# A change to a kernel

A Trainium2 kernel in raw Bass. Each change is traced through the code before it is run; then its result is given, and at the end why.

## The inputs

From the reference program:

~~~python
D_MODEL = 1024
BATCH = 1
SEQ = 1024
DEPTH = 1
RWKV_HEADS = 8
RWKV_HEAD_DIM = 64
RWKV_DIM = RWKV_HEADS * RWKV_HEAD_DIM
DECAY_LORA = 64
ICLR_LORA = 64
GATE_LORA = 128
RWKV_GN_EPS = 64e-5
FOX_HEADS = 8
FOX_HEAD_DIM = 64
FOX_DIM = FOX_HEADS * FOX_HEAD_DIM
Q_BLOCK = 128
SSM_HEADS = 16
SSM_HEAD_DIM = 64
SSM_DIM = SSM_HEADS * SSM_HEAD_DIM
SSM_GROUPS = 2
SSM_STATE = 128
CONV_WIDTH = 4
SSD_CHUNK = 128
SSM_CONV_DIM = SSM_DIM + 2 * SSM_GROUPS * SSM_STATE
NORM_EPS = 1e-5
N_BRANCHES = 3
RWKV_COLS = 3 * RWKV_DIM + DECAY_LORA + ICLR_LORA + GATE_LORA
FOX_COLS = 3 * FOX_DIM + FOX_HEADS
SSM_COLS = SSM_DIM + SSM_CONV_DIM + SSM_HEADS
GATE_COLS = N_BRANCHES * D_MODEL
OFF_FOX = RWKV_COLS
OFF_SSM = OFF_FOX + FOX_COLS
OFF_GATE = OFF_SSM + SSM_COLS
IN_COLS = OFF_GATE + GATE_COLS
N_EXPERTS = 32
N_EXPERT_GROUPS = 4
EXPERTS_PER_GROUP = N_EXPERTS // N_EXPERT_GROUPS
TOP_K = 2
D_EXPERT = 512
DISPATCH_BLOCK = 128
DEEPNORM_ALPHA = (2 * DEPTH) ** 0.25
~~~

The reference program's inputs, by name, type and shape:

~~~text
x: float32 [1, 1024, 1024]
w_in: float32 [1, 1024, 8984]
rwkv_mu: float32 [1, 1792]
rwkv_w0: float32 [1, 512]
rwkv_w_up: float32 [1, 64, 512]
rwkv_a0: float32 [1, 512]
rwkv_a_up: float32 [1, 64, 512]
rwkv_g_up: float32 [1, 128, 512]
rwkv_k_k: float32 [1, 512]
rwkv_k_a: float32 [1, 512]
rwkv_r_k: float32 [1, 512]
rwkv_gn_g: float32 [1, 512]
rwkv_gn_b: float32 [1, 512]
fox_f_bias: float32 [1, 8]
ssm_conv_w: float32 [1, 4, 1536]
ssm_conv_b: float32 [1, 1536]
ssm_dt_bias: float32 [1, 16]
ssm_a_log: float32 [1, 16]
ssm_d: float32 [1, 16]
ssm_norm_g: float32 [1, 1024]
gate_bias: float32 [1, 3, 1024]
w_br_rwkv: float32 [1, 512, 1024]
w_br_fox: float32 [1, 512, 1024]
w_br_ssm: float32 [1, 1024, 1024]
w_out: float32 [1, 1024, 1024]
ln1_g: float32 [1, 1024]
ln1_b: float32 [1, 1024]
router_w: float32 [1024, 32]
router_bias: float32 [32]
exp_w_gate: float32 [1, 32, 1024, 512]
exp_w_up: float32 [1, 32, 1024, 512]
exp_w_down: float32 [1, 32, 512, 1024]
ln2_g: float32 [1, 1024]
ln2_b: float32 [1, 1024]
~~~

## The kernel

This version passes the check below. Parts that the changes do not touch are left out, as marked.

~~~python
from contextlib import ExitStack
import numpy as np
import concourse.bass as bass
from concourse import mybir
F32 = mybir.dt.float32
F32R = mybir.dt.float32r
BF16 = mybir.dt.bfloat16
I32 = mybir.dt.int32
U32 = mybir.dt.uint32
ALU = mybir.AluOpType
ACT = mybir.ActivationFunctionType
AX = mybir.AxisListType
P = 128
D = 1024
T = 1024
KD = D // P
NT = T // P
HALF = 512
RH, HD = 8, 64
RT = RH * HD // P
FH = 8
SH, SG, SN = 16, 2, 128
ST = SH * HD // P
NCONV = 12
TAPS = 4
E, EG, EPG = 32, 4, 8
DE = 512
FF = DE // P
# ... lines 29 to 35 left out
T_R, T_K, T_V, T_WA, T_G = 0, 4, 8, 12, 13
T_FQ, T_FK = 14, 18
T_Z, T_XBC = 22, 30
T_GATE = 42
N_TILES = 66
GATES_IN_SI = [3 * KD - 2, 3 * KD - 1]
# ... lines 42 to 77 left out
class Chain:
    def __init__(self, eng, sem, per_round=0):
        self.eng, self.sem, self.n, self.base, self.per_round = eng, sem, 0, 0, per_round
# ... lines 81 to 86 left out
        self.eng.wait_ge(self.sem, self.base + self.n)
# ... lines 88 to 93 stand in the diff
        return self
# ... lines 95 to 101 stand in the diff
    def ps(self, name, shape, dt=F32):
        return self.ctx.enter_context(self.nc.psum_tensor(f"{self.stage}_ps_{name}", shape, dt))
    def sem(self, name):
# ... lines 105 to 111 stand in the diff
def col(k, name, i=0):
    return k.cols[:, bass.ds(i + COLS[name], 1)]
def mat(k, name, n=P, at=0):
    m, at = (k.rwkv_mats, at - RWKV_MATS) if MATS[name] >= RWKV_MATS else (k.mats, at)
    return m[:, MATS[name] + at:MATS[name] + at + n]
# ... lines 117 to 124 left out
    for half in halves:
        at = slice(half * HALF, (half + 1) * HALF)
# ... lines 127 to 139 left out
        self.loaded, self.rounded, self.ready, self.stood = (s.sem(n) for n in (
            "w_loaded", "w_rounded", "w_ready", "w_stood"))
        self.used = used
# ... lines 143 to 146 left out
    def load(self, eng, k, t, tile):
        eng.wait_ge(self.ready, t + 1)
        eng.dma_start(self.full[:, :, :], k.w_tiles[bass.ds(tile, 1)].rearrange("a p k c -> (a p) k c")
                      ).then_inc(self.loaded, 16)
# ... lines 151 to 163 left out
        self.loaded, self.rounded, self.ready, self.stood = (s.sem(n) for n in (
            "w_loaded", "w_rounded", "w_ready", "w_stood"))
        self.used = used
# ... lines 167 to 170 left out
    def load(self, eng, k, t, j, tile):
        n = 2 * t + j
        if n >= 1:
            eng.wait_ge(self.ready, n)
        eng.dma_start(self.full[:, :, :], k.w_tiles[tile][:, j * self.HK:(j + 1) * self.HK, :]).then_inc(self.loaded, 16)
# ... lines 176 to 180 left out
        at = slice(j * self.HK, (j + 1) * self.HK)
# ... lines 182 to 191 left out
        self.loaded, self.rounded, self.ready, self.stood = (s.sem(n) for n in (
            "w_loaded", "w_rounded", "w_ready", "w_stood"))
        self.used = used
# ... lines 195 to 198 left out
    def load(self, eng, k, u, tile, j):
        eng.wait_ge(self.ready, u)
        eng.dma_start(self.full[:, :, :], k.w_tiles[bass.ds(tile, 1), :, j * self.HK:(j + 1) * self.HK, :].rearrange(
            "a p k c -> (a p) k c")).then_inc(self.loaded, 16)
# ... lines 203 to 210 left out
        ps = [s.ps(f"t{b}", [P, KD, P]) for b in range(N_PS)]
        w, warm = s.sb("w", [P, KD, P]), s.sb("warm", [P, 1])
        ident_in, consts_in, warmed = (s.sem(n) for n in ("ident_in", "consts_in", "warmed"))
        w_in, w_rounded, w_stood, w_ready = (s.sem(n) for n in ("w_in", "w_rounded", "w_stood", "w_ready"))
# ... lines 215 to 242 left out
                        last = nc.tensor.transpose(ps[t % N_PS][:, c, :], xs[t][:, c * P:(c + 1) * P], mat(k, "ident"))
# ... lines 244 to 259 left out
BLK = 32
PER_HEAD = P // BLK
def rwkv_inputs(nc, k):
    with Space(nc, "ri") as s:
# ... lines 264 to 270 left out
        tok = k.slab[:, 4:7, :].rearrange("p a (n t) -> p a n t", t=P)
# ... lines 272 to 275 left out
        ps_a, ps_b = s.ps("a", [P, 2, HALF]), s.ps("b", [P, 2, HALF])
# ... lines 277 to 293 left out
        tiles = [T_WA, T_G] + [t + i for i in range(RT) for t in (T_K, T_R)] + [T_V + i for i in range(RT)]
        V_AT = 2 + 2 * RT
# ... lines 296 to 298 left out
        def flat(ps):
            return ps[:, :, :].rearrange("p a b -> p (a b)")
# ... lines 301 to 306 left out
        with s.block() as block:
            @block.sync
            def _(sp):
# ... lines 310 to 325 left out
                def load(t, j):
                    w.load(sp, k, t, j, tiles[t])
# ... lines 328 to 351 left out
                load(V_AT + 2, 0)
                store_pairs(last, 0)
                store_pairs(last, 1)
# ... lines 355 to 363 stand in the diff
                load(V_AT + 3, 1)
                def store_bonus(i):
                    sp.wait_ge(bonus_ready, i + 1)
# ... lines 367 to 374 stand in the diff
                sp.wait_ge(inv_turned, 2)
                for g in range(2):
                    sp.dma_start(k.blocks_d[2, g * P:(g + 1) * P, :], flat_blocks(inv_t, g)).then_inc(inv_out, 16)
# ... lines 378 to 385 stand in the diff
            @block.gpsimd
            def _(pool):
                for t in range(1, len(tiles)):
# ... lines 389 to 427 left out
                        last = nc.tensor.transpose(by_chunk(out)[:, c, :], src(c), mat(k, "ident"))
# ... lines 429 to 524 left out
            def _(act):
# ... lines 526 to 623 left out
                def keep_ahead(n, ps, to):
                    act.wait_ge(projected, GATE_AT + n + 1)
                    nc.scalar.activation(to, flat(ps), ACT.Sigmoid, bias=col(k, "gate_bias", ahead[n])).then_inc(ahead_kept, 1)
# ... lines 627 to 634 stand in the diff
                tt, stt, ts = v.tensor_tensor, v.scalar_tensor_tensor, v.tensor_scalar
                then = Chain(dve, link)
                mu = k.cols[:, COLS["mu"]:COLS["mu"] + T_G + 1]
# ... lines 638 to 710 left out
def rwkv_chunks(nc, k):
    with Space(nc, "rc") as s:
# ... lines 713 to 715 left out
        tok = [k.room[:, 0:3, :].rearrange("p a t -> p (a t)").rearrange("p (b n t) -> p b n t", b=2, n=3)[:, b] for b in range(2)]
        gate = k.room[:, KD + 1, :]
# ... lines 718 to 723 left out
        state = [states[:, b * RT * HD:(b + 1) * RT * HD].rearrange("p (t d) -> p t d", t=RT) for b in range(2)]
        ps_m = [s.ps(f"m{n}", [P, HALF]) for n in range(2)]
        ps_g = s.ps("g", [P, 2, HALF])
        ps_l = [s.ps(f"l{n}", [P, HALF]) for n in range(2)]
        ps_p, ps_y = s.ps("p", [P, HALF]), s.ps("y", [P, HALF])
        loaded, x_in = ([s.sem(f"{n}{b}") for b in range(2)] for n in ("loaded", "x_in"))
        prod, masked = ([s.sem(f"{n}{o}") for o in range(2)] for n in ("prod", "masked"))
        used, gate_kept, gate_out = (s.sem(n) for n in ("used", "gate_kept", "gate_out"))
        w = UnitWeights(s, used, k)
        (z5_done, z5_copied, x5_done, x5_copied, z6_done, z6_copied, x6_done, x6_copied) = (s.sem(n) for n in (
# ... lines 734 to 740 stand in the diff
            return ps_l[n][:, :].rearrange("p (a h t) -> p a h t", a=2, h=RH)
# ... lines 742 to 756 left out
        with s.block() as block:
# ... lines 758 to 789 left out
            def _(pe):
# ... lines 791 to 855 left out
                def through(back, n):
# ... lines 857 to 871 left out
                    for t in range(RT):
                        pair = []
# ... lines 874 to 879 left out
                        elif n == 1:
                            for h, o, q, cols in pair:
                                last = strips(ps_y, cols, xt[b][:, h, :], p1[:, h, :], True, True)
# ... lines 883 to 891 stand in the diff
                            at = slice(t * P, (t + 1) * P)
                            for h, o, q, cols in pair:
                                mm(ps_y[q, at], state[b][:, t, :], ar[b][:, t, o, P:2 * P], start=True, stop=False)
# ... lines 895 to 925 left out
            def _(dve):
# ... lines 927 to 932 left out
                def step(front, back):
                    if front is not None:
# ... lines 935 to 937 left out
                        for n, out in ((0, ab), (1, ak)):
                            for m in range(2):
                                for o in range(2):
                                    dve.wait_ge(prod[o], 4 * c + 2 * n + m + 1)
                                    h = 4 * m + o
                                    tt(out[b][:, h:h + 3:2, :], ps_m[o][:, :].rearrange("p (h t) -> p h t", h=2), masks, ALU.mult
                                       ).then_inc(masked[o], 1)
# ... lines 945 to 951 stand in the diff
            def _(pool):
                for b in range(2):
                    for t in (x, xt):
                        nc.gpsimd.memset(t[b][:, :, :], 0.0).then_inc(zeroed[b], 1)
# ... lines 956 to 1018 left out
def rwkv_merge(nc, k):
    with Space(nc, "ro") as s:
# ... lines 1021 to 1027 left out
        gate = [k.room[:, KD + b, :] for b in range(2)]
        w = k.merged[:, KD - 1, :].rearrange("p (a c) -> p a c", a=KD)
        w_in, w_rounded, w_stood, w_ready = (s.sem(n) for n in ("w_in", "w_rounded", "w_stood", "w_ready"))
        ps_m = [s.ps(f"m{b}", [P, 2, HALF]) for b in range(2)]
# ... lines 1032 to 1034 left out
        up_loaded, gate_loaded = ([s.sem(f"{n}{b}") for b in range(2)] for n in ("up_loaded", "gate_loaded"))
        (bonus_loaded, summed, centered, sq_ready, squares_summed, gate_done, eps_set, log_ready, sd_ready, gated, last, o_rounded,
# ... lines 1037 to 1042 stand in the diff
            for h in range(2):
                m = nc.tensor.matmul(out[:, h, :], lhs, rhs[:, h * HALF:(h + 1) * HALF], start=True, stop=True)
            return m
        with s.block() as block:
            @block.sync
            def _(sp):
# ... lines 1049 to 1070 left out
                sp.wait_ge(w_ready, 1)
                sp.dma_start(w[:, :, :], k.w_tiles[T_FQ]).then_inc(w_in, 16)
                for i in range(KD):
# ... lines 1074 to 1079 stand in the diff
                sp.wait_ge(stored, 16 * (KD - 1))
# ... lines 1081 to 1095 left out
            def _(pe):
# ... lines 1097 to 1124 left out
                for i in range(KD):
# ... lines 1126 to 1130 left out
                    for half in range(2):
                        q = slice(half * HALF, (half + 1) * HALF)
                        for c in range(RT):
                            if i == 0 and half == 0:
# ... lines 1135 to 1140 stand in the diff
                act.wait_ge(eps_set, 1)
                def round_o(i):
                    act.wait_ge(gated, i + 1)
# ... lines 1144 to 1168 left out
            def _(dve):
# ... lines 1170 to 1181 left out
                for i in range(RT):
# ... lines 1183 to 1193 left out
                    nc.vector.tensor_tensor(k.rwkv_oT[:, i, :], yn[:, :], flat(ps_g), ALU.mult).then_inc(gated, 1)
# ... lines 1195 to 1206 stand in the diff
    with Space(nc, "fp") as s:
        w_v = k.mixer_oT.rearrange("p a (b c) -> p (a b) c", c=HALF)
# ... lines 1209 to 1219 left out
        ps = [s.ps(f"t{b}", [P, 2, HALF]) for b in range(2)]
# ... lines 1221 to 1226 left out
        rounded, v_ready, small_ready, cums_stored, stood = (s.sem(n) for n in (
            "rounded", "v_ready", "small_ready", "cums_stored", "stood"))
# ... lines 1229 to 1350 left out
                v.tensor_copy(last_row[:, :], mat(k, "ident")[:, P - 1:P].to_broadcast([P, P])).then_inc(row_ready, 1)
# ... lines 1352 to 1390 left out
def fox_attend(nc, k):
    with Space(nc, "fa") as s:
        PAIRS, LONG, QW = NT // 2, NT // 2, 32
# ... lines 1394 to 1405 left out
        gate = w[:, :, :].rearrange("p a c -> p (a c)")
        gate_done, gate_kept, gate_out = (s.sem(n) for n in ("gate_done", "gate_kept", "gate_out"))
        w_in, w_rounded, w_stood, w_ready = (s.sem(n) for n in ("w_in", "w_rounded", "w_stood", "w_ready"))
# ... lines 1409 to 1433 left out
                def load(h, b):
                    def part(n, at):
                        return k.fox_qk[n, bass.ds(at, 1)].rearrange("o d s -> (o d) s")
                    for to, src in ((q_both[b][0:HD, :], part(0, h)), (q_both[b][HD:P, :], part(1, h)),
                                    (k_high[b][0:HD, :], part(0, h + FH)), (k_high[b][HD:P, :], part(0, h + FH)),
                                    (q_high[b][0:HD, :], part(0, h)), (k_low[b][0:HD, :], part(1, h + FH)),
                                    (q_high[b][HD:HD + 2, :], k.fox_c[:, bass.ds(h, 1)].rearrange("n o s -> (n o) s")),
                                    (k_low[b][HD + 2:HD + 4, :], k.fox_c[:, bass.ds(h, 1)].rearrange("n o s -> (n o) s"))):
                        sp.dma_start(to.bitcast(F32), src).then_inc(loaded[b], 16)
# ... lines 1443 to 1477 left out
                        t = nc.tensor.transpose(ps_u[:, j, :], p_short[:, j * P:(j + 1) * P], mat(k, "ident"))
# ... lines 1479 to 1484 left out
                        t = nc.tensor.transpose(ps_t[:, j, :], p_long[:, j * P:(j + 1) * P], mat(k, "ident"))
# ... lines 1486 to 1489 left out
                        t = nc.tensor.transpose(ps_t[:, j, :], p_long[:, j * P:(j + 1) * P], mat(k, "ident"))
# ... lines 1491 to 1528 left out
                        m = nc.tensor.transpose(ps_t[:, (i % 2) * 4 + t, :], o[:, i, t * P:(t + 1) * P], mat(k, "ident"))
# ... lines 1530 to 1593 left out
                v.tensor_copy(eye[:, :], mat(k, "ident")).then_inc(consts, 1)
                v.tensor_scalar(far[:, :], mat(k, "before"), NEG, None, ALU.mult).then_inc(consts, 1)
# ... lines 1596 to 1636 left out
def ssm_inputs(nc, k):
    with Space(nc, "si") as s:
# ... lines 1639 to 1642 left out
        ps = [s.ps(f"t{b}", [P, 2, HALF]) for b in range(2)]
        ps_t = s.ps("turn", [P, NT, P])
        projected, copied, convolved, silu_done, kept, turned, turn_copied = (s.sem(n) for n in (
# ... lines 1646 to 1651 stand in the diff
            with eng.Fori(0, ST // 2) as i:
                for b in range(2):
                    body(2 * i + b, b, True)
            for t in range(ST, NCONV):
                body(t, t % 2, t < n_turned)
        with s.block() as block:
# ... lines 1658 to 1664 stand in the diff
                w.load(sp, k, NCONV + 2, T_Z)
# ... lines 1666 to 1672 left out
                        m = nc.tensor.transpose(ps_t[:, c, :], out[b][:, c * P:(c + 1) * P], mat(k, "ident"))
# ... lines 1674 to 1721 left out
            def _(pool):
# ... lines 1723 to 1737 left out
                pool.wait_ge(w.ready, NCONV + 4)
                pool.wait_ge(kept, NCONV + 2)
            @block.vector
            def _(dve):
# ... lines 1742 to 1747 stand in the diff
                    link = Chain(dve, last)
                    link.base = t * 3
                    dve.wait_ge(copied, t + 3)
                    dve.wait_ge(silu_done, t + 1)
# ... lines 1752 to 1775 left out
def ssm_mix(nc, k):
    PAIRS, PER = SH // 2, ST // SG
    with Space(nc, "sm") as s:
        lm = [k.mixer_oT[:, b, :].rearrange("p (c t) -> p c t", t=P) for b in range(2)]
        grow = k.mixer_oT[:, 2, :]
# ... lines 1781 to 1785 left out
        ps_z = k.ps_z
        ahead_kept, ahead_out = s.sem("ahead_kept"), s.sem("ahead_out")
        ps_y, ps_f, ps_d = (s.ps(n, [P, NT, P]) for n in ("y", "f", "d"))
        lm_in = [s.sem(f"lm_in{b}") for b in range(2)]
        (grow_in, cb_done, cb_masked, xd_ready, starts_ready, least_ready, l_ready, m_ready, d_done, st_ready, carried_done,
         carried_grown, diag_done, y_taken, grow_added, z_done, silu_done, gated, squared, acc_added, summed, root_done,
         inv_done, normed, eps_set, link_s) = (s.sem(n) for n in (
             "grow_in", "cb_done", "cb_masked", "xd_ready", "starts_ready", "least_ready", "l_ready", "m_ready", "d_done", "st_ready",
# ... lines 1794 to 1799 stand in the diff
            return p[:, :, :].rearrange("p a b -> p (a b)")
        def adds_before(i):
            return i // PER * (PER - 2) + max(0, min(i % PER, PER - 1) - 1)
        with s.block() as block:
# ... lines 1804 to 1908 left out
            def _(act):
# ... lines 1910 to 1916 left out
                def silu(i):
# ... lines 1918 to 1924 stand in the diff
                        else:
                            act.wait_ge(summed, i // PER)
                    else:
                        act.wait_ge(ahead_out, 16)
                    nc.scalar.activation(zs[:, :], flat(ps_z), ACT.Silu).then_inc(silu_done, 1)
                def square(i):
                    act.wait_ge(gated, i + 1)
                    if i == PER:
                        act.wait_ge(normed, PER)
                    to = acc if i % PER == 0 else zs
                    nc.scalar.activation(to[:, :], y(i), ACT.Square).then_inc(squared, 1)
# ... lines 1936 to 1945 left out
                act.dma_start(k.gates_d[GATES_IN_SI[1]], zs[:, :]).then_inc(ahead_out, 16)
# ... lines 1947 to 1962 stand in the diff
                def add(i):
                    if i % PER in (1, 2):
                        pool.wait_ge(squared, i + 1)
                        if i % PER == 2:
                            pool.wait_ge(acc_added, adds_before(i))
# ... lines 1968 to 1970 left out
                for i in range(PAIRS):
                    if i >= 1:
                        add(i - 1)
# ... lines 1974 to 1979 stand in the diff
# ... lines 1980 to 2021 left out
                def take(i):
                    dve.wait_ge(diag_done, i + 1)
                    v.scalar_tensor_tensor(y(i), y(i), col(k, "ssm_d", i), flat(ps_y), ALU.mult, ALU.add).then_inc(y_taken, 1)
                    dve.wait_ge(y_taken, i + 1)
                    dve.wait_ge(carried_grown, i + 1)
                    v.tensor_tensor(y(i)[:, P:T], y(i)[:, P:T], grow[:, P:T], ALU.add).then_inc(grow_added, 1)
                def gate(i):
# ... lines 2029 to 2038 stand in the diff
# ... lines 2039 to 2043 left out
                for i in range(PAIRS):
# ... lines 2045 to 2063 stand in the diff
        w_b = s.sb("w_b", [P, RT, P])
# ... lines 2065 to 2067 left out
        gate = k.room[:, KD, :]
        ps_g = [s.ps(f"g{b}", [P, 2, HALF]) for b in range(2)]
        ps_b = [s.ps(f"b{b}", [P, 2, HALF]) for b in range(2)]
        b_in, b_rounded, b_ready, b_stood, o_rounded, o_ready = (s.sem(m) for m in (
            "b_in", "b_rounded", "b_ready", "b_stood", "o_rounded", "o_ready"))
        g_done, b_done, g_ready, merged, termed, summing, before_in, stored = (s.sem(m) for m in (
            "g_done", "b_done", "g_ready", "merged", "termed", "summing", "before_in", "stored"))
# ... lines 2075 to 2081 stand in the diff
            return t[:, bass.ds(i, 1), :].rearrange("p a t -> p (a t)")
        def tiles(eng, body):
            for i in range(KD):
                body(i, i % 2)
        with s.block() as block:
            @block.sync
            def _(sp):
                def load(i, b):
                    if 1 <= i < n_own:
                        w.load(sp, k, i, i + (T_GATE + n * KD))
                    if i == n_own:
                        w.load(sp, k, n_own, T_XBC)
                    sp.wait_ge(b_ready, i + 1)
                    sp.dma_start(w_b[:, :, :], k.w_br[bass.ds(i, 1), :, at:at + n_c, :].rearrange(
                        "a p k c -> (a p) k c")).then_inc(b_in, 16)
                w.start(sp)
                sp.sem_inc(b_ready, 1)
                tiles(sp, load)
                with sp.Fori(0, KD - 1) as i:
# ... lines 2101 to 2108 stand in the diff
                def cut(i, b):
                    if 1 <= i < n_own:
                        w.cut(pool, i, b)
                    pool.wait_ge(b_done, i + 1)
# ... lines 2113 to 2138 left out
            def _(act):
# ... lines 2140 to 2150 left out
                for sem, at in ((before_in, slice(0, 2)), (rest_in, slice(2, KD))):
                    act.dma_start(k.merged[:, at, :], k.merged_d[at].rearrange("i p t -> p i t")).then_inc(sem, 16)
                sigmoid(0, 0)
                for j, g in enumerate(made[:-1]):
# ... lines 2155 to 2162 stand in the diff
                dve.sem_inc(merged, 2)
# ... lines 2164 to 2167 left out
                def term(i, b):
                    if i < n_own:
                        g = gate
# ... lines 2171 to 2177 stand in the diff
                    nc.vector.tensor_tensor(g, g, flat(ps_b[b]), ALU.mult).then_inc(summing, 1)
                    dve.wait_ge(summing, i + 1)
# ... lines 2180 to 2194 stand in the diff
            "y_gated", "y_squared", "squares_summed", "root_done", "inv_done", "normed", "eps_set"))
        PER = ST // SG
# ... lines 2197 to 2202 stand in the diff
            return p[:, :, :].rearrange("p a b -> p (a b)")
        with s.block() as block:
# ... lines 2205 to 2219 left out
            def _(pe):
# ... lines 2221 to 2242 left out
                for i in range(KD):
# ... lines 2244 to 2248 left out
                    pe.wait_ge(w.ready, t + 2)
                    for half in range(2):
                        q = slice(half * HALF, (half + 1) * HALF)
                        for c in range(ST):
                            if i == 0:
# ... lines 2254 to 2265 stand in the diff
                act.wait_ge(eps_set, 1)
                nc.scalar.activation(k.ssm_acc[:, :], flat(ps[3]), ACT.Ln, bias=eps[:, :], scale=1.0 / (PER * P)
# ... lines 2268 to 2270 left out
                for i in range(n_own):
# ... lines 2272 to 2274 left out
                    if i == n_own - 2:
                        act.wait_ge(half_left, 1)
                        act.wait_ge(normed, PER)
                        for half in range(2):
                            if half == 1:
                                act.wait_ge(used, n_own + 2)
                            for c in range(ST):
                                nc.scalar.copy(k.x_high[:, c, tokens[half]], k.ssm[:, c, tokens[half]]).then_inc(o_rounded, 1)
# ... lines 2283 to 2288 stand in the diff
                for t in range(PER, ST):
                    nc.vector.scalar_tensor_tensor(k.ssm[:, t, :], k.ssm[:, t, :], col(k, "norm_g", t), k.ssm_acc[:, :],
                                                   ALU.mult, ALU.mult).then_inc(normed, 1)
                dve.wait_ge(normed, PER)
                for half in range(2):
                    for c in range(ST):
                        dve.wait_ge(o_rounded, half * ST + c + 1)
# ... lines 2296 to 2302 stand in the diff
                    else:
                        dve.wait_ge(made_in, 16 * len(GATES_IN_SI))
                    dve.wait_ge(used, n_own + i + 3)
                    if i >= 2:
                        dve.wait_ge(summed, i - 1)
# ... lines 2308 to 2314 stand in the diff
    v.bn_stats(stats[:, 1, :], r[:, HALF:D]).then_inc(halves, 1)
    wait_apart(dve, halves, aggregated[2], stood)
# ... lines 2317 to 2324 left out
    tt, ts = v.tensor_tensor, v.tensor_scalar
# ... lines 2326 to 2368 left out
        ps = [s.ps(f"t{b}", [P, 2, HALF]) for b in range(2)]
# ... lines 2370 to 2374 left out
        w_rounded, w_ready, high_ready, low_ready = (s.sem(n) for n in ("w_rounded", "w_ready", "high_ready", "low_ready"))
# ... lines 2376 to 2382 left out
        def tiles(eng, body):
            with eng.Fori(0, NT // 2) as i:
                for b in range(2):
                    body(2 * i + b, b)
# ... lines 2387 to 2397 left out
                def load(t, b):
                    sp.dma_start(r[b][:, :], x_rows[bass.ds(t, 1)].rearrange("a p d -> (a p) d")).then_inc(x_in[b], 16)
# ... lines 2400 to 2439 left out
                        m = nc.tensor.transpose(ps_t[:, c, :], x1[b][:, c * P:(c + 1) * P], mat(k, "ident"))
# ... lines 2441 to 2537 left out
                def norm(t, b):
                    link = Chain(dve, last)
                    link.base = t * 3
                    dve.wait_ge(x_in[b], (t - b) * 8 + 16)
                    dve.wait_ge(projected, t + 3)
                    v.scalar_tensor_tensor(r[b][:, :], r[b][:, :], ALPHA, ps[b][:, :, :].rearrange("p a b -> p (a b)"),
                                           ALU.mult, ALU.add).then_inc(mixed, 1)
                    dve.wait_ge(mixed, t + 3)
                    dve.wait_ge(stored[b], (t - b) * 8 + 16)
                    dve.wait_ge(turned, t + 1)
                    layer_norm(nc, dve, link, r[b], x1[b][:, :], ln, mv, stats, sd, halves, stood, (aggregated, 1, t + 1),
                               lambda: dve.wait_ge(root_done, t + 1)).then_inc(x1_ready, 1)
# ... lines 2550 to 2571 left out
        before = s.sb("before", [P, NT + 1, E])
# ... lines 2573 to 2585 left out
        (last, picked, counted, ranked, listed, slots_done, high_done, done, cleared) = (s.sem(n) for n in (
            "last", "picked", "counted", "ranked", "listed", "slots_done", "high_done", "done", "cleared"))
# ... lines 2588 to 2678 left out
def load_expert(eng, k, e, part, h, to=None):
    to = part if to is None else to
# ... lines 2681 to 2687 left out
        gate, h = s.sb("gate", [P, DE]), s.sb("h", [P, DE])
        xt, ht = ([s.sb(f"{n}{i}", [P, c, P], F32R) for i in range(2)] for n, c in (("xt", KD), ("ht", FF)))
        y = [s.sb(f"y{b}", [P, D]) for b in range(2)]
        ps_x, ps_y = s.ps("x", [P, KD, P]), s.ps("y", [P, 2, HALF])
# ... lines 2692 to 2696 left out
        affinity, summed, shared, first_issued = (s.sem(n) for n in ("affinity", "summed", "shared", "first_issued"))
        IDLE_AT_HEAD = 14
        used = [s.sem(f"used{i}") for i in range(3)]
        (x_turned, x_high_ready, x_low_ready, silu_done, h_ready, h_turned, h_high_ready, h_low_ready, y_kept) = (
            s.sem(n) for n in ("x_turned", "x_high_ready", "x_low_ready", "silu_done", "h_ready", "h_turned", "h_high_ready",
                               "h_low_ready", "y_kept"))
# ... lines 2703 to 2705 left out
        def pairs(eng, body, lo=0, hi=E // 2, first=0):
# ... lines 2707 to 2712 left out
                def load(e, part):
                    for h in range(2):
                        sp.wait_ge(low_ready[part], 2 * e - 1 + h)
                        load_expert(sp, k, e, part, h)
# ... lines 2717 to 2775 left out
                        m = nc.tensor.transpose(ps_x[:, c, :], xb[b][:, c::KD], mat(k, "ident"))
# ... lines 2777 to 2790 left out
                        m = nc.tensor.transpose(ps_h[:, c, :], h[:, c::FF], mat(k, "ident"))
# ... lines 2792 to 2842 left out
                def silu(e):
                    act.wait_ge(used[0], e + 2)
                    act.wait_ge(h_ready, e + 1)
                    nc.scalar.activation(gate[:, :], ps_g[:, :], ACT.Silu).then_inc(silu_done, 1)
# ... lines 2847 to 2949 left out
        xt, gate, h, ht = s.sb("xt", [P, KD, P]), s.sb("gate", [P, DE]), s.sb("h", [P, DE]), s.sb("ht", [P, FF, P])
        y = s.sb("y", [P, D])
        ps_x, ps_y = s.ps("x", [P, KD, P]), s.ps("y", [P, 2, HALF])
# ... lines 2953 to 2993 left out
                        m = nc.tensor.transpose(ps_x[:, c, :], xb[:, c::KD], mat(k, "ident"))
# ... lines 2995 to 3002 left out
                        m = nc.tensor.transpose(ps_h[:, c, :], h[:, c::FF], mat(k, "ident"))
# ... lines 3004 to 3039 left out
        ps = [s.ps(f"t{b}", [P, 2, HALF]) for b in range(2)]
# ... lines 3041 to 3110 left out
                def norm(t):
                    b = t % 2
                    dve.wait_ge(squared, t + 1)
                    v.scalar_tensor_tensor(r[b][:, :], r[b][:, :], less[b][:, :], ln[:, 0, :], ALU.add, ALU.mult
                                           ).then_inc(scaled, 1)
                    dve.wait_ge(root_done, t + 1)
                    v.reciprocal(sd[b][:, :], sd[b][:, :]).then_inc(inv_ready, 1)
                    dve.wait_ge(inv_ready, t + 1)
                    dve.wait_ge(scaled, t + 1)
                    if t >= 2:
                        dve.wait_ge(stored[b], 16 * (t // 2))
                    v.scalar_tensor_tensor(res[b][:, :], r[b][:, :], sd[b][:, :], ln[:, 1, :], ALU.mult, ALU.add
                                           ).then_inc(normed, 1)
# ... lines 3124 to 3129 left out
class Trunk:
    def __init__(self, a):
# ... lines 3132 to 3139 left out
        self.exp_up, self.exp_down, self.out = (
# ... lines 3141 to 3146 stand in the diff
        k.mats = sb("mats", [P, RWKV_MATS])
        k.cols = sb("cols", [P, N_COLS])
# ... lines 3149 to 3155 left out
        room = early.enter_context(nc.sbuf_tensor("room", [P, NCONV - SG, T], F32))
# ... lines 3157 to 3172 left out
        with ExitStack() as mixers:
            def mixer_sb(name, shape, dt=F32):
                return mixers.enter_context(nc.sbuf_tensor(name, shape, dt))
# ... lines 3176 to 3180 left out
            with ExitStack() as rwkv:
                k.gate_out = rwkv.enter_context(nc.semaphore("gate_out"))
                k.slab, k.rwkv_mats, k.decays = (rwkv.enter_context(nc.sbuf_tensor(n, shape, F32)) for n, shape in (
# ... lines 3184 to 3216 left out
    def tiles(w):
        kk, n = w.shape
        return np.ascontiguousarray(w.reshape(kk // P, P, n // P, P).transpose(2, 1, 0, 3))
# ... lines 3220 to 3258 left out
~~~

## The check

Each version is built for the chip and then run in the instruction-level simulator with its race detector on. The run must end, and the outputs must be finite and agree with the reference within bounds. A version can fail by a data race, a semaphore race, a deadlock, NaN or inf, wrong values, a read of memory that it has not written, or a refusal by the build. The simulator fills memory that was never written with NaN and refuses most reads of bytes that still belong to an earlier tile.

## Change 1, to the kernel above

~~~diff
--- before.py
+++ after.py
@@ -88,6 +88,7 @@
     def done(self):
         assert self.n == self.per_round, (self.n, self.per_round)
 class Space:
+    held = []
     def __init__(self, nc, stage):
         self.nc, self.stage, self.ctx, self.sems = nc, stage, ExitStack(), []
     def __enter__(self):
@@ -95,7 +96,9 @@
     def __exit__(self, *a):
         if a[0] is None:
             self.nc.clear_and_free_semaphores(self.sems)
-            self.nc.all_engine_barrier()
+            held = [self.nc.alloc_semaphore(f"{self.stage}_held{sem.num}", num=sem.num) for sem in self.sems]
+            self.nc.prepend_free_semaphores([sem.num for sem in Space.held])
+            Space.held = held
         return self.ctx.__exit__(*a)
     def sb(self, name, shape, dt=F32):
         return self.ctx.enter_context(self.nc.sbuf_tensor(f"{self.stage}_sb_{name}", shape, dt))
@@ -105,7 +108,7 @@
         self.sems.append(self.nc.alloc_semaphore(f"{self.stage}_{name}"))
         return self.sems[-1]
     def block(self):
-        return self.nc.Block()
+        return self.nc.Block(no_gpsimd_drain=True)
 def wait_apart(eng, sem, value, stood):
     eng.wait_ge(sem, value)
     eng.sem_inc(stood, 1)
@@ -355,9 +358,9 @@
                 sp.wait_ge(pairs_out, 64 * RT)
                 for g in range(2):
                     sp.dma_start(flat_blocks(lb, g), k.blocks_d[0, g * P:(g + 1) * P, :]).then_inc(lb_in, 16)
+                load(V_AT + 2, 1)
                 store_tok(last, 1)
                 store_tok(last, 2)
-                load(V_AT + 2, 1)
                 for n, g in enumerate(ahead):
                     sp.dma_start(ahead_full[n], k.w_tiles[T_GATE + g]).then_inc(ahead_in[n], 16)
                 load(V_AT + 3, 0)
@@ -367,8 +370,7 @@
                     sp.dma_start(k.bonus_d[i], k.bonus[:, i, :]).then_inc(bonus_out, 16)
                 for i in range(RT):
                     store_v(i)
-                    if i < RT - 2:
-                        store_bonus(i)
+                    store_bonus(i)
                 sp.wait_ge(solved, 1)
                 for g in range(2):
                     sp.dma_start(k.blocks_d[1, g * P:(g + 1) * P, :], flat_blocks(inv, g)).then_inc(inv_out, 16)
@@ -378,8 +380,6 @@
                 sp.wait_ge(ch_out, 16 * RT)
                 sp.wait_ge(tok_out, 32 * RT)
                 sp.wait_ge(v_out, 16 * RT)
-                store_bonus(last - 1)
-                store_bonus(last)
                 sp.wait_ge(ahead_ready, 3)
                 sp.wait_ge(inv_out, 64)
                 sp.wait_ge(bonus_out, 16 * RT)
@@ -627,8 +627,8 @@
                     act.wait_ge(ahead_kept, n + 1)
                     act.dma_start(k.gates_d[ahead[n]], to).then_inc(ahead_out[n], 16)
                 keep_ahead(0, ps_a, rkk)
+                keep_ahead(1, ps_b, k.mixer_oT[:, 0, :])
                 act.wait_ge(ahead_out[0], 16)
-                keep_ahead(1, ps_b, k.mixer_oT[:, 0, :])
             @block.vector
             def _(dve):
                 v = nc.vector
@@ -734,7 +734,7 @@
             "z5_done", "z5_copied", "x5_done", "x5_copied", "z6_done", "z6_copied", "x6_done", "x6_copied"))
         p_done, u_done, y_done, s_done, p_copied, u_copied, y_copied, s_scaled, ready = (s.sem(n) for n in (
             "p_done", "u_done", "y_done", "s_done", "p_copied", "u_copied", "y_copied", "s_scaled", "ready"))
-        zeroed, stood = [s.sem(f"zeroed{b}") for b in range(2)], s.sem("stood")
+        zeroed, stood, s_summed = [s.sem(f"zeroed{b}") for b in range(2)], s.sem("stood"), s.sem("s_summed")
         def rows(m, at):
             return slice(2 * m * BLK + at * BLK, 2 * m * BLK + at * BLK + BLK)
         def side(n):
@@ -883,9 +883,7 @@
                         elif n == 2:
                             at = slice(t * HD, (t + 1) * HD)
                             for h, o, q, cols in pair:
-                                mm(ps_p[q, at], mat(k, "ident")[:, q], state[b][:, t, :], start=True, stop=False)
-                            for h, o, q, cols in pair:
-                                mm(ps_p[q, at], tok[b][:, 1, cols], u[:, h, :], start=False, stop=False)
+                                mm(ps_p[q, at], tok[b][:, 1, cols], u[:, h, :], start=True, stop=False)
                             for h, o, q, cols in pair:
                                 last = mm(ps_p[q, at], tok[b][:, 2, cols], tok[b][:, 0, cols], start=False, stop=True)
                         else:
@@ -945,7 +943,10 @@
                     if back is not None:
                         bc, bb = back[0], back[1]
                         dve.wait_ge(s_done, bc + 1)
-                        tt(state[1 - bb][:, :, :], ps_p[:, 0:RT * HD].rearrange("p (t d) -> p t d", d=HD),
+                        tt(state[1 - bb][:, :, :], ps_p[:, 0:RT * HD].rearrange("p (t d) -> p t d", d=HD), state[bb][:, :, :],
+                           ALU.add).then_inc(s_summed, 1)
+                        dve.wait_ge(s_summed, bc + 1)
+                        tt(state[1 - bb][:, :, :], state[1 - bb][:, :, :],
                            k.decays[:, :, bass.ds(bc, 1)].to_broadcast([P, RT, HD]), ALU.mult).then_inc(s_scaled, 1)
                 steps(dve, step)
             @block.gpsimd
@@ -1037,6 +1038,7 @@
          o_ready, b_in, b_rounded, b_ready, b_stood, b_done, merged, stored) = (s.sem(n) for n in (
              "bonus_loaded", "summed", "centered", "sq_ready", "squares_summed", "gate_done", "eps_set", "log_ready", "sd_ready",
              "gated", "last", "o_rounded", "o_ready", "b_in", "b_rounded", "b_ready", "b_stood", "b_done", "merged", "stored"))
+        half_done, half_merged = s.sem("half_done"), s.sem("half_merged")
         def flat(ps):
             return ps[:, :, :].rearrange("p a b -> p (a b)")
         def both(out, lhs, rhs):
@@ -1074,6 +1076,8 @@
                     if i + 2 < KD:
                         branch(i + 2)
                     sp.wait_ge(merged, i + 1)
+                    if i == KD - 1:
+                        sp.wait_ge(half_merged, 1)
                     sp.dma_start(k.merged_d[i], k.merged[:, i, :]).then_inc(stored if i < KD - 1 else k.merged_out, 16)
                     if i + 2 < KD:
                         gates(i + 2)
@@ -1135,6 +1139,8 @@
                                 pe.wait_ge(o_ready, c + 1)
                             m = times(nc, ps_m[i % 2][:, half, :], (high_b[i % 2][:, c, :], low_b[i % 2][:, c, :]),
                                       (high_o[:, c, q], low_o[:, c, q]), c == 0, c == RT - 1)
+                        if i == KD - 1 and half == 0:
+                            m.then_inc(half_done, 1)
                     m.then_inc(b_done, 1)
             @block.scalar
             def _(act):
@@ -1195,12 +1201,18 @@
                     dve.wait_ge(gated, i + 1)
                 for i in range(RT - 2, RT):
                     remain(i)
-                for i in range(KD):
+                for i in range(KD - 1):
                     dve.wait_ge(gate_loaded[i % 2], 16 * (i // 2) + 16)
                     dve.wait_ge(b_done, i + 1)
-                    if i == KD - 1:
-                        dve.wait_ge(w_ready, 2)
                     nc.vector.tensor_tensor(k.merged[:, i, :], gate[i % 2], flat(ps_m[i % 2]), ALU.mult).then_inc(merged, 1)
+                i = KD - 1
+                dve.wait_ge(gate_loaded[i % 2], 16 * (i // 2) + 16)
+                dve.wait_ge(w_ready, 2)
+                for half, ready, done in ((0, (half_done, 1), half_merged), (1, (b_done, KD), merged)):
+                    q = slice(half * HALF, (half + 1) * HALF)
+                    dve.wait_ge(*ready)
+                    nc.vector.tensor_tensor(k.merged[:, i, q], gate[i % 2][:, q], ps_m[i % 2][:, half, :], ALU.mult).then_inc(done, 1)
+                dve.wait_ge(half_merged, 1)
                 dve.wait_ge(merged, KD)
 DT_AT, SMALL = 32, 48
 def fox_project(nc, k):
@@ -1646,6 +1658,7 @@
             "projected", "copied", "convolved", "silu_done", "kept", "turned", "turn_copied"))
         pads, last = s.sem("pads"), s.sem("last")
         gate_kept, gate_out = s.sem("gate_kept"), s.sem("gate_out")
+        last_termed, last_merged = s.sem("last_termed"), s.sem("last_merged")
         w = SplitWeights(s, projected, k)
         n_turned = NCONV - SG
         def tiles(eng, body):
@@ -1658,7 +1671,10 @@
             @block.sync
             def _(sp):
                 w.start(sp)
-                for t in range(1, NCONV):
+                w.load(sp, k, 1, 1 + T_XBC)
+                sp.wait_ge(last_merged, 1)
+                sp.dma_start(k.merged_d[KD - 1], k.merged[:, KD - 1, :]).then_inc(k.merged_out, 16)
+                for t in range(2, NCONV):
                     w.load(sp, k, t, t + T_XBC)
                 for n, g in enumerate(GATES_IN_SI):
                     w.load(sp, k, NCONV + n, T_GATE + g)
@@ -1742,6 +1758,11 @@
                 dve.sem_inc(convolved, 2)
                 nc.vector.memset(raw[:, 0:8], 0.0).then_inc(pads, 1)
                 dve.wait_ge(pads, 1)
+                nc.vector.tensor_tensor(k.last_gate, k.last_gate, k.last_branch[:, :, :].rearrange("p a b -> p (a b)"), ALU.mult
+                                        ).then_inc(last_termed, 1)
+                dve.wait_ge(last_termed, 1)
+                nc.vector.tensor_tensor(k.merged[:, KD - 1, :], k.merged[:, KD - 1, :], k.last_gate, ALU.add).then_inc(last_merged, 1)
+                dve.wait_ge(last_merged, 1)
                 def tap(t, n):
                     return k.cols[:, bass.ds(t + (COLS["conv_w"] + n * NCONV), 1)]
                 def body(t, b, turn):
@@ -1794,6 +1815,7 @@
              "carried_done", "carried_grown", "diag_done", "y_taken", "grow_added", "z_done", "silu_done", "gated", "squared",
              "acc_added", "summed", "root_done", "inv_done", "normed", "eps_set", "link_s"))
         w = HalvedWeights(s, z_done, k)
+        k.last_y, k.last_grow = ps_y, grow
         def y(i):
             return k.ssm[:, i, :]
         def flat(p):
@@ -1918,7 +1940,9 @@
                     act.wait_ge(z_done, i + 1)
                     if i >= 1:
                         j = (i - 1) % PER
-                        if j == 0:
+                        if i == PER + 1:
+                            act.wait_ge(gated, i)
+                        elif j == 0:
                             act.wait_ge(squared, i)
                         elif j < PER - 1:
                             act.wait_ge(acc_added, adds_before(i))
@@ -1947,16 +1971,19 @@
                 spread(0)
                 spread(1)
                 for i in range(PAIRS):
-                    if i >= 1:
+                    if i >= 1 and i != PER + 1:
                         square(i - 1)
                     if i == PER:
                         root(0)
-                    silu(i)
+                    if i + 1 < PAIRS:
+                        silu(i)
                     if i == PER:
                         inverse(0)
                     if i + 1 < PAIRS:
                         spread(2 * i + 2)
                         spread(2 * i + 3)
+                    if i == PER + 1:
+                        square(PER)
             @block.gpsimd
             def _(pool):
                 tt = nc.gpsimd.tensor_tensor
@@ -1974,6 +2001,7 @@
                     if i + 2 <= PAIRS:
                         for j in range(2):
                             w.cut(pool, i + 2, j)
+                pool.wait_ge(acc_added, (PER - 2) * SG)
                 pool.wait_ge(w.ready, 2 * PAIRS + 2)
             @block.vector
             def _(dve):
@@ -2029,10 +2057,10 @@
                     dve.wait_ge(silu_done, i + 1)
                     dve.wait_ge(grow_added, i + 1)
                     v.tensor_tensor(y(i), y(i), zs[:, :], ALU.mult).then_inc(gated, 1)
-                def norm(g):
+                def norm(g, lo, hi):
                     dve.wait_ge(inv_done, g + 1)
                     dve.wait_ge(squared, PER * (g + 1))
-                    for j in range(PER):
+                    for j in range(lo, hi):
                         t = PER * g + j
                         v.scalar_tensor_tensor(y(t), y(t), col(k, "norm_g", t), acc[:, :], ALU.mult, ALU.mult).then_inc(normed, 1)
                 scale_x(0)
@@ -2045,19 +2073,22 @@
                     if i + 1 < PAIRS:
                         scale_x(i + 1)
                     if i == PER + 1:
-                        norm(0)
+                        norm(0, 0, PER // 2)
                     grown(i)
                     if i + 1 < PAIRS:
                         scan(i + 1)
+                        if i == PER + 1:
+                            norm(0, PER // 2, PER)
                         least(2 * i + 2)
                         least(2 * i + 3)
-                    take(i)
-                    if i + 1 < PAIRS:
+                        take(i)
                         mask(2 * i + 2)
                         gate(i)
                         mask(2 * i + 3)
                 dve.wait_ge(normed, PER)
-                dve.wait_ge(grow_added, PAIRS)
+                dve.wait_ge(grow_added, PAIRS - 1)
+                dve.wait_ge(gated, PAIRS - 1)
+                dve.wait_ge(carried_grown, PAIRS)
 def merge_branch(nc, k, n, made):
     n_c, at, o = RT, n * RT, k.mixer_oT
     with Space(nc, f"mg{n}") as s:
@@ -2075,7 +2106,9 @@
         w = SplitWeights(s, g_done, k)
         n_own = KD - len(made)
         kept = [s.sb(f"made{j}", [P, T]) for j in range(len(made) - 1)]
-        made_gate, made_in, rest_in = kept + kept[:1], s.sem("made_in"), s.sem("rest_in")
+        made_gate, made_in, rest_in = kept + [k.room[:, KD, :]], s.sem("made_in"), s.sem("rest_in")
+        last_in = s.sem("last_in")
+        k.last_branch, k.last_gate = ps_b[(KD - 1) % 2], gate
         def flat(p):
             return p[:, :, :].rearrange("p a b -> p (a b)")
         def tile_of(t, i):
@@ -2101,8 +2134,6 @@
                     sp.wait_ge(merged, i + 3)
                     sp.dma_start(k.merged_d[bass.ds(i, 1)].rearrange("a p t -> (a p) t"), tile_of(k.merged, i)
                                  ).then_inc(stored, 16)
-                sp.wait_ge(merged, KD + 2)
-                sp.dma_start(k.merged_d[KD - 1], k.merged[:, KD - 1, :]).then_inc(k.merged_out, 16)
                 sp.wait_ge(stored, 16 * (KD - 1))
             @block.gpsimd
             def _(pool):
@@ -2155,8 +2186,9 @@
                     act.dma_start(made_gate[j][:, :], k.gates_d[g]).then_inc(made_in, 16)
                 for i in range(1, KD):
                     sigmoid(i, i % 2)
-                act.wait_ge(termed, n_own + 3)
-                act.dma_start(made_gate[-1][:, :], k.gates_d[made[-1]]).then_inc(made_in, 16)
+                act.wait_ge(termed, n_own + 2)
+                act.dma_start(made_gate[-1][:, :], k.gates_d[made[-1]]).then_inc(last_in, 16)
+                act.wait_ge(last_in, 16)
             @block.vector
             def _(dve):
                 dve.sem_inc(termed, 2)
@@ -2171,7 +2203,7 @@
                         dve.wait_ge(g_ready, i + 3)
                     else:
                         g = made_gate[i - n_own][:, :]
-                        dve.wait_ge(made_in, 16 * (len(made) - (i < KD - 1)))
+                        dve.wait_ge(made_in, 16 * (len(made) - 1))
                     if i == 2:
                         dve.wait_ge(rest_in, 16)
                     dve.wait_ge(b_done, i + 3)
@@ -2180,15 +2212,17 @@
                     nc.vector.tensor_tensor(tile_of(k.merged, i), tile_of(k.merged, i), g, ALU.add).then_inc(merged, 1)
                     dve.wait_ge(merged, i + 3)
                     dve.sem_inc(termed, 1)
-                tiles(dve, term)
-                dve.wait_ge(merged, KD + 2)
+                for i in range(KD - 1):
+                    term(i, i % 2)
+                dve.wait_ge(merged, KD + 1)
 def merge_fox(nc, k):
     merge_branch(nc, k, 1, GATES_AHEAD)
 def merge_ssm(nc, k):
     gates = [k.mixer_oT[:, c, :] for c in range(RT)] + [k.ssm[:, ST + c, :] for c in range(NCONV - ST)]
     with Space(nc, "mg2") as s:
         term = [k.ssm_zs, k.ssm_acc]
-        ps = [s.ps(f"g{b}", [P, 2, HALF]) for b in range(4)]
+        banks = [s.ps(f"g{b}", [P, 2, HALF]) for b in range(4)]
+        ps = banks[2:] + banks[:2]
         (used, gate_kept, o_rounded, o_ready, termed, summed, before_in) = (s.sem(m) for m in (
             "used", "gate_kept", "o_rounded", "o_ready", "termed", "summed", "before_in"))
         y_gated, y_squared, squares_summed, root_done, inv_done, normed, eps_set = (s.sem(m) for m in (
@@ -2197,6 +2231,8 @@
         last, eps = k.ssm[:, ST - 1, :], s.sb("eps", [P, 1])
         made_in, n_own = s.sem("made_in"), KD - len(GATES_IN_SI)
         half_left = s.sem("half_left")
+        silu_done, taken, grow_added = s.sem("silu_done"), s.sem("taken"), s.sem("grow_added")
+        half_done, last_termed, last_summed = s.sem("half_done"), s.sem("last_termed"), s.sem("last_summed")
         w = SplitWeights(s, used, k)
         tokens = [slice(half * HALF, (half + 1) * HALF) for half in range(2)]
         def flat(p):
@@ -2254,12 +2290,15 @@
                                 pe.wait_ge(o_ready, half * ST + c + 1)
                             last = times(nc, ps[t % 4][:, half, :], (w.high[t % 2][:, c, :], w.low[t % 2][:, c, :]),
                                          (k.x_high[:, c, q], k.x_low[:, c, q]), c == 0, c == ST - 1)
+                        if i == KD - 1 and half == 0:
+                            last.then_inc(half_done, 1)
                     last.then_inc(used, 1)
             @block.scalar
             def _(act):
                 act.dma_start(k.merged[:, :, :], k.merged_d.rearrange("i p t -> p i t")).then_inc(before_in, 16)
                 for g in GATES_IN_SI:
                     act.dma_start(gates[g - 2 * KD], k.gates_d[g]).then_inc(made_in, 16)
+                nc.scalar.activation(k.ssm_zs[:, :], flat(k.ps_z), ACT.Silu).then_inc(silu_done, 1)
                 act.wait_ge(y_gated, 1)
                 nc.scalar.activation(k.ssm_zs[:, :], last, ACT.Square).then_inc(y_squared, 1)
                 act.wait_ge(squares_summed, 1)
@@ -2283,6 +2322,11 @@
             @block.vector
             def _(dve):
                 nc.vector.memset(eps[:, :], NORM_EPS).then_inc(eps_set, 1)
+                nc.vector.scalar_tensor_tensor(last, last, col(k, "ssm_d", ST - 1), flat(k.last_y), ALU.mult, ALU.add).then_inc(taken, 1)
+                dve.wait_ge(taken, 1)
+                nc.vector.tensor_tensor(last[:, P:T], last[:, P:T], k.last_grow[:, P:T], ALU.add).then_inc(grow_added, 1)
+                dve.wait_ge(grow_added, 1)
+                dve.wait_ge(silu_done, 1)
                 nc.vector.tensor_tensor(last, last, k.ssm_zs[:, :], ALU.mult).then_inc(y_gated, 1)
                 dve.wait_ge(inv_done, 1)
                 dve.wait_ge(y_squared, 1)
@@ -2296,7 +2340,7 @@
                         nc.vector.tensor_tensor(k.x_low[:, c, tokens[half]], k.ssm[:, c, tokens[half]],
                                                 k.x_high[:, c, tokens[half]], ALU.subtract).then_inc(o_ready, 1)
                 dve.wait_ge(before_in, 16)
-                for i in range(KD):
+                for i in range(KD - 1):
                     b = i % 2
                     if i < n_own:
                         dve.wait_ge(gate_kept, i + 1)
@@ -2308,7 +2352,18 @@
                     nc.vector.tensor_tensor(term[b][:, :], gates[i], flat(ps[(n_own + i) % 4]), ALU.mult).then_inc(termed, 1)
                     dve.wait_ge(termed, i + 1)
                     nc.vector.tensor_tensor(k.merged[:, i, :], k.merged[:, i, :], term[b][:, :], ALU.add).then_inc(summed, 1)
-                dve.wait_ge(summed, KD)
+                i, b = KD - 1, (KD - 1) % 2
+                dve.wait_ge(made_in, 16 * len(GATES_IN_SI))
+                dve.wait_ge(summed, i - 1)
+                for half, ready in ((0, (half_done, 1)), (1, (used, n_own + KD + 2))):
+                    at = tokens[half]
+                    dve.wait_ge(*ready)
+                    nc.vector.tensor_tensor(term[b][:, at], gates[i][:, at], ps[(n_own + i) % 4][:, half, :], ALU.mult
+                                            ).then_inc(last_termed, 1)
+                    dve.wait_ge(last_termed, half + 1)
+                    nc.vector.tensor_tensor(k.merged[:, i, at], k.merged[:, i, at], term[b][:, at], ALU.add).then_inc(last_summed, 1)
+                dve.wait_ge(summed, KD - 1)
+                dve.wait_ge(last_summed, 2)
 def layer_norm(nc, dve, link, r, out, ln, mv, stats, sd, halves, stood, aggregated, wait_root):
     v = nc.vector
     link(v.bn_stats(stats[:, 0, :], r[:, 0:HALF]))
@@ -3141,6 +3196,7 @@
             a["exp_up"], a["exp_down"], a["out"])
 def trunk(nc, aps, stages=None):
     k = Trunk(aps)
+    Space.held = []
     with ExitStack() as ctx:
         def sb(name, shape, dt=F32):
             return ctx.enter_context(nc.sbuf_tensor(name, shape, dt))
~~~

### Trace

1. The hunks, in order.
 - Space: `held` list; the exit barrier is removed and the numbers of a stage's semaphores are given back one stage later. `block()` passes `no_gpsimd_drain=True`.
 - rwkv_inputs: `load(V_AT + 2, 1)` moves ahead of two `store_tok`; all `store_bonus(i)` run in the loop; `keep_ahead(1, ...)` moves before the wait on `ahead_out[0]`.
 - rwkv_chunks: the identity matmul on state leaves `ps_p`; the DVE adds the state, with `s_summed`.
 - rwkv_merge: last tile split in halves, `half_done`, `half_merged`.
 - ssm_inputs: the last Fox term is multiplied and added here, from `k.last_gate` and `k.last_branch`; `k.merged_d[KD-1]` is stored here.
 - ssm_mix: the last pair's take, gate, silu and square leave; `norm` is split; `k.last_y`, `k.last_grow` are kept.
 - merge_branch: the last term leaves; `made_gate[-1]` becomes `k.room[:, KD, :]`, with `last_in`.
 - merge_ssm: PSUM list rotated; silu, take and gate of the last pair; last tile in halves.
 - trunk: resets `Space.held`.

2. Space. A stage clears its semaphores at exit, takes the numbers back as `held`, then frees the previous stage's. Stage n+1 allocates on entry to its body, when stage n's numbers are held and stage n-1's are free, so adjacent stages never share numbers. Is the clear ordered with late waits? The Block still ends before the clear; what a Block's end and `clear_and_free_semaphores` synchronize is not printed. A stage n-1 number reused in n+1 was cleared before stage n's Block ended, so stage n's block end lies between. The count of live semaphores is at most two stages' worth plus the globals. The largest printed stages: rwkv_merge has about 40, ssm_mix about 40; 256 exist per core. That fits.

3. Does SBUF or PSUM reuse across stages need the removed barrier? The Block's own end stands between them. `no_gpsimd_drain` drops a Pool drain, so Pool's work must be awaited by somebody. In ssm_mix the diff adds `pool.wait_ge(acc_added, (PER - 2) * SG)`, with PER = 8 // 2 = 4 and SG = 2, that is 4. The adds per group are those for i%PER in 1, 2 (and the last at 3 elsewhere); `adds_before(8)` = 2*2 + 0 = 4. Consistent with the passing formula. `dve.wait_ge(carried_grown, PAIRS)` covers the last `grown`. Other stages' Pool tails are unprinted or have waits such as `pool.wait_ge(w.ready, NCONV + 4)`.

4. rwkv_inputs order. `load(V_AT+2, 1)` has n = 2t+1 and waits `ready` n, depending on the cut of the preceding half. Loads stay in the order (V_AT+2,0), (V_AT+2,1), (V_AT+3,0), (V_AT+3,1). Moving it ahead of `store_tok(last, 1)` means that sp stops on `ready` before the stores. Could the cut depend on those stores? `ready` for half 0 of tile V_AT+2 depends on its load and on `used` of tile V_AT, which needs PSUM consumers; whether one waits `tok_out` for tile last is in left-out lines. `store_bonus(RT-2)` and `store_bonus(last)` now precede `solved`; bonus_ready comes after V tiles by name, and `store_v(i)` for the same i already stands before it. Whether DVE produces the last bonus before something needing `inv_turned` stores is also unprinted. The old order put `sp.wait_ge(inv_turned, 2)` first; `inv_out` is awaited by sp only in the printed lines.

5. `keep_ahead(1, ps_b, k.mixer_oT[:, 0, :])`: its source is ps_b and its target another buffer than `rkk`. The wait on `ahead_out[0]` only covers the store of rkk before exit. A second ACT-queue DMA may now be in flight at once, and `ahead_out[n]` is a separate semaphore each. The end wait on ahead_out[1] lies in unprinted lines, as before the change.

6. rwkv_chunks, state sum. Old: ps_p = state + tok1·u + tok2·tok0, then times decay. New: ps_p = tok1·u (start=True) + tok2·tok0, then `state[1-bb] = ps_p + state[bb]`, wait, times decay. Algebra equal. Start flags: for each pair two heads go to q rows (quadrants 0-1 or 2-3), at columns t*HD. The loop is all heads start=True, then all stop. Within one quadrant there is one head per pair, and one group is closed before the next t starts, as before. A start clears bits of the whole bank × quadrants, yet earlier t groups are finished. Is q really two disjoint quadrant pairs? `mat(ident)[:, q]` as lhsT with q of HD gives output rows q, and the old form used start per head likewise.

7. Does the contraction `tok[b][:, 1, cols]` cover the output rows q? The old second matmul wrote the same `ps_p[q, at]`, so yes. Races: `state[1-bb]` is written at step bc, while PE may still read it from step bc-1. The old DVE op wrote the same buffer after `s_done >= bc+1`, and PE runs in order, so its reads of step bc-1 are past. `state[bb]` is read by DVE; its next writer is DVE itself at bc+1, after `s_summed` waited. PE reads the new state after `s_scaled`, now on the second op only; the intermediate sum is unseen by PE. Its own RAW is closed by `dve.wait_ge(s_summed, bc + 1)`. RAW between `state[bb]`'s previous `s_scaled` write and this read: DVE has no explicit wait on `s_scaled` in the printed lines! Old DVE never read state. Order: step bc waits `s_done >= bc+1`; PE's step bc read state[bb] in `ar` matmuls and u after waiting `s_scaled` for bc, so the s_done wait is transitively after it. The value `n` order puts the y product (reads state) in a later branch, but p1 = state product precedes u, which precedes s. Closed by the chain through `s_done`. First trip: states are zeroed or set before PE reads them; the same chain holds.

8. rwkv_merge. The last tile i = 7: half 0's last matmul increments `half_done`, half 1's `b_done` to 8. DVE reads `ps_m[1][:, 0, :]` while PE writes `[:, 1, :]`. `[P, 2, HALF]` F32 has 2 KiB per half, so a half is a bank; no collision. One semaphore per increment: `m.then_inc` on distinct matmuls, since m is rebound. `merged` reaches 8 by half 1; sp waits both. `half_merged` and `half_done` are used once. PE's i+2 wait on `merged` does not occur after 7. Good.

9. merge_branch, term 7. made has 2+ entries, n_own = KD - len(made). `kept` has len(made)-1. `made_in` now counts len(made)-1 DMAs, and all gates i = n_own..6 wait for exactly all of them. The last: `act.wait_ge(termed, n_own + 2)` then DMA into `made_gate[-1]` = `k.room[:, KD, :]`, which is `gate` (the line `gate = k.room[:, KD, :]` stands in the function). `termed` starts at 2 and rises by one per finished term; n_own + 2 means terms 0..n_own-1 are done, the last readers of gate. Later sigmoids? `for i in range(1, KD): sigmoid` precedes on ACT; for i >= n_own its body is left out, presumably guarded. ACT awaits `last_in`, so the bytes have landed by stage end. `termed` is incremented by `sem_inc` after `merged` wait, sound.

10. Branch 7's PSUM: `k.last_branch = ps_b[1]`; nobody in mg1 reads it. Is PE finished when the stage ends? `b_done` for i = 7 was waited by DVE's term (b_done, 10); now DVE stops at term 6. Pool's `cut` waits `pool.wait_ge(b_done, i + 1)`, below 10. With offset 2, the final value is 10. Who awaits PE's last matmul? The Block's end decides, unless left-out tail lines in pe/pool do. The DVE then reads `k.last_branch` in ssm_inputs with no semaphore wait in the diff before it: first `dve.wait_ge(pads, 1)`, then the multiply. A Block that drains engines and barriers them would order this; `no_gpsimd_drain` names a drain that is only dropped for Pool, which suggests that the rest stay.

11. PSUM after mg1 exit: `ps_b[1]` is freed, and the "si" stage allocates `ps` t0, t1 (4 banks) and `ps_t` turn [P, 8, 128] F32 = 4 KiB (2 banks): six banks. mg1 allocates g0, g1, b0, b1: eight banks, with b1 in banks 6-7. si uses banks 0-5 if the allocator is a stack, leaving 6-7 intact — unless `k.ps_z` occupies two. `ps_z = k.ps_z` in ssm_mix with y, f, d (6 banks) gives 8 in all; mg1's own 8 banks mean ps_z is not live then. If ps_z is allocated after mg1 and before si, it takes banks 0-1, and si's six fill 2-7.

12. That would overwrite the branch. Who writes the overlap? With ps_z lowest, si's `turn` would be b1, since ps t0, t1 precede it. Its first transpose comes after `silu_done` of tile 0, whose DVE convolution follows the last-term multiply on DVE and its `last_termed` wait. So even then order closes it: DVE convolves only after the multiply. With ps_z absent, banks 6-7 are untouched. Either layout is safe, in value; ownership of freed bytes in raw allocation is the risk.

13. `k.last_gate` = room[:, KD, :]. room is [P, NCONV - SG = 10, T]; index 8. si's xbc outputs that land in `room` could overwrite it; those writes follow the DVE conv, after the multiply in DVE order. `k.merged[:, 7, :]` was loaded through `rest_in`, waited at i == 2. The SP store waits `last_merged` after `w.load(1)`; loads of t = 2 wait behind a short DVE chain that needs nothing from sp. `k.merged`'s later reuse is behind `k.merged_out`, count unchanged at one store per stage.

14. ssm_mix. ACT for i = 0..6 does silu; zs is the shared buffer. i = 5 (PER+1): square(4) is deferred after silu(5), and silu(5) waits `gated` 5. square(4) writes `acc` (4 % 4 == 0), after `normed` 4, so zs is free. DVE: norm(0) is halved; its second half follows scan(6), then gate(5). ACT sits in square(4) waiting `normed` 4 after spread(12), spread(13). DVE's norm halves need `inv_done` 1 and `squared` 4 only, and scan(6) needs PE. Neither scan(6) nor `grown(5)` needs spread(12). Next silu(6) waits on `acc_added` for j = 1: square(5) first, then Pool. Closed.

15. Last pair: i = 7 on ACT does square(6) only, into zs; group-1 sum of tile 6 on Pool `add(6)`. Silu 7 moves to merge_ssm writing `k.ssm_zs` — after Pool's add of zs, closed by `acc_added` 4. `flat(k.ps_z)`: z_done 8 must be met by stage end; PE's tail. DVE exits with `grow_added` 7, `gated` 7, `carried_grown` 8; `diag_done` 8 is awaited by nobody printed, so `ps_y` again rests on the Block's end. grow is mixer_oT[:, 2]; `gates` in merge_ssm includes `mixer_oT[:, c, :]` for c in range(RT=4), so c = 2 is the same row.

16. Who writes that row first? Own gates i < n_own = 6 go to `gates[i]` by ACT's sigmoid loop, which stands after ACT waits `y_gated`, `squares_summed`. `y_gated` follows `grow_added`, the read. Closed. GATES_IN_SI map to gates[6], gates[7] = `k.ssm[:, 10..11]`. ps: banks = g0..g3 at 8 banks; ps_z would be freed or overlap. Old order used ps[3] for sums. New list is [g2, g3, g0, g1], so the first weight tiles go to t%4 with t = n_own + i = 6, 7: ps[2], ps[3] = g0, g1; the own gates fill ps[0] first, that is g2, g3. `ps_y` and `ps_z` must be unwritten until read: if ps_z is banks 0-1 and y is 2-3, they are g0 and g1, exactly what is used late, so the rotation protects them. ps[2] = g0 is first written by gate 2's matmuls, which wait for `w.ready` and may precede silu's read of ps_z only if unguarded; the PE lines are left out. Silu is ACT's first compute, but it stands after DMA issues without waits, while gate 2 needs `w.ready` 3 and two weight tiles of 8 matmul chunks each; `gate_kept` of gate 0 is ACT's work after `y_gated`, but a four-slot ring would wait that only at gate 4. `ps[3]` holds the squares sum, after `y_squared`, hence after take and silu. Order for ps[2] rests on unseen PE lines: the diff touches no PE wait there. Whether gates 0, 1 and 2 could all run freely before the sum in ps[3] is unprinted. If so, matmuls of gate 2 into g0 against ACT's Silu read of the same banks have nothing that orders them in printed code. Left-out line 2221 to 2242 decide.

17. Final halves: `half_done` on i = 7, t = 13, ps[1] = g3, half banks distinct. `summed` i-1 = 6 frees term[1], last used at i = 5. k.merged[:, 7] is covered by before_in, and that load from merged_d by `k.merged_out` waited in unseen lines or at stage ends. `used` final n_own + KD + 2 = 16 equals the old n_own + i + 3 at 7.

18. Weighing. The arithmetic, counts and in-stage orders all close. The riskiest access is merge_ssm's Silu and take reads of the carried `k.ps_z` and `k.last_y` against PE's new gates; the rotation, chosen for it, defers those banks, and DVE's chain to `y_gated` closes ps[3]. Next are the barrier's removal and the carried PSUM reads after a Block end. No certain fault was met; the forecast is a pass, with a race as the main alternative.

Verdict before the run: it passes the check (chance of passing: 66 in 100).

### Result

The version passed the check. It also gave the right result on a Trainium2 chip.

## Why change 1 passed

A near version failed with a semaphore race:

~~~text
SemaphoreRace: DVE (I-9964) waits for semaphore $178 mg1_made_in >= 64, which can be met by Activation (I-9915) (incremented it to 16), Activation (I-9916) (incremented it to 32), Activation (I-9917) (incremented it to 48), Activation (I-9918) (incremented it to 64) and also by Activation (I-9916) (incremented it to 32), Activation (I-9917) (incremented it to 48), Activation (I-9918) (incremented it to 64), Activation (I-9926) (incremented it to 80): on hardware the wait may pass after either.
~~~

From that version to this one:

~~~diff
--- before.py
+++ after.py
@@ -2108,4 +2108,5 @@
         kept = [s.sb(f"made{j}", [P, T]) for j in range(len(made) - 1)]
         made_gate, made_in, rest_in = kept + [k.room[:, KD, :]], s.sem("made_in"), s.sem("rest_in")
+        last_in = s.sem("last_in")
         k.last_branch, k.last_gate = ps_b[(KD - 1) % 2], gate
         def flat(p):
@@ -2187,6 +2188,6 @@
                     sigmoid(i, i % 2)
                 act.wait_ge(termed, n_own + 2)
-                act.dma_start(made_gate[-1][:, :], k.gates_d[made[-1]]).then_inc(made_in, 16)
-                act.wait_ge(made_in, 16 * len(made))
+                act.dma_start(made_gate[-1][:, :], k.gates_d[made[-1]]).then_inc(last_in, 16)
+                act.wait_ge(last_in, 16)
             @block.vector
             def _(dve):
~~~

The place that could most easily have broken is the last gate's DMA in `merge_branch`. The message counts four increments to 64 and a fifth to 80, so `len(made)` is 5 and `n_own` is 8 - 5 = 3.

ACT waits `act.wait_ge(termed, n_own + 2)`, that is 5. `termed` starts at 2, so this only proves that terms 0, 1 and 2 have read `gate`. DVE first waits for a made gate at term 3, with `dve.wait_ge(made_in, 16 * (len(made) - 1))`, 64. The fifth DMA can therefore be in flight while the first four are.

In the near version that DMA ended in `.then_inc(made_in, 16)`, and the message names exactly this: 64 reached by I-9915 to I-9918, or by I-9916, I-9917, I-9918 and I-9926. The passing line sends the fifth to its own `last_in`, so 64 means all four.

The deciding rule is in the message and the Trainium skill's DMA page: completions are not FIFO, and where DMAs in flight share a semaphore, a later one can fill the count that a wait means for an earlier one. The first four may share `made_in`, because the wait for 64 needs all of them. The kernel before the change shared it safely: `act.wait_ge(termed, n_own + 3)` held the fifth until term 3, which had already waited for 64. `act.wait_ge(last_in, 16)` then lands the gate before the stage ends.

The trace in hindsight. The forecast was right. Step 9 decided it: it noted that `made_in` now covers `len(made)-1` DMAs and that the last has `last_in`. It did not say that sharing would race; step 18 ranked other places riskier.

False: step 2, "rwkv_merge has about 40" among "the largest printed stages". The printed names there give 30; `rwkv_chunks` gives 36 and `ssm_mix` 34. Step 18, "in-stage orders all close", contradicts step 16, which left one open. Step 1 is false that the last pair's gate and square leave `ssm_mix`: the old code there already ended with `gate(6)` and `square(6)`, and the `y_gated` and `y_squared` lines of `merge_ssm` stand unchanged in the diff. Only the last take and silu move.

Steps 3, 10 and 15 rested on an unprinted Block end, steps 4 and 16 on left-out lines, steps 11 and 12 on a guessed allocation. Step 16's `w.ready` 3 is unsupported. The pass settles these doubts for the checker, and the chip run gave right values.

To carry over. When an earlier wait releases an extra DMA, check whether its increment can fill a count that another engine still waits for on the same semaphore. If the earlier DMAs may be in flight then, give it its own semaphore, hold it until their count has been waited for, or make the wait's count need all of them.
